# A change to a kernel

A Trainium2 kernel in Tile. Each change is traced through the code before it is run; then its result is given, and at the end why.

## The inputs

From the reference program:

~~~python
D_MODEL = 1024
BATCH = 1
SEQ = 512
DEPTH = 2
CHUNK = 64
N_A_LAYERS = DEPTH // 2
N_B_LAYERS = DEPTH - N_A_LAYERS
A_HEADS = 4
A_DV = D_MODEL // A_HEADS
A_DQK = A_DV // 2
A_QK_W = A_HEADS * A_DQK
A_V_W = A_HEADS * A_DV
A_PROJ = 2 * A_QK_W + 2 * A_V_W + 2 * A_HEADS
B_HEADS = 16
B_DH = D_MODEL // B_HEADS
B_KV_PROJ = 2 * D_MODEL + B_HEADS
Q_BLOCK = 128
D_FF = 4 * D_MODEL
EPS = 1e-6
kernel_name = "yoco_mlstm_fox_adaln_encoder"
_drawn_inputs = setup_inputs
def setup_inputs(seed: int = 0) -> dict:
    key = jax.random.key(seed)
    ks = jax.random.split(key, 17)
    f32 = jnp.float32
    nrm = lambda k, shape: jax.random.normal(k, shape, f32)
    d = D_MODEL
    return {
        "x": nrm(ks[0], (BATCH, SEQ, d)),
        "c": nrm(ks[1], (BATCH, d)),
        "ada_w": nrm(ks[2], (DEPTH, d, 6 * d)) * (0.5 * d ** -0.5),
        "ada_b": nrm(ks[3], (DEPTH, 6 * d)) * 0.02,
        "a_w_in": nrm(ks[4], (N_A_LAYERS, d, A_PROJ)) * d ** -0.5,
        "a_b_i": nrm(ks[5], (N_A_LAYERS, A_HEADS)) * 0.1,
        "a_b_f": jnp.linspace(3.0, 6.0, A_HEADS, dtype=f32)[None, :] + 0.1 * nrm(ks[6], (N_A_LAYERS, A_HEADS)),
        "a_head_gain": 1.0 + 0.02 * nrm(ks[7], (N_A_LAYERS, A_HEADS, A_DV)),
        "a_w_out": nrm(ks[8], (N_A_LAYERS, A_V_W, d)) * A_V_W ** -0.5,
        "kv_gain": 1.0 + 0.02 * nrm(ks[9], (d,)),
        "b_w_kv": nrm(ks[10], (d, B_KV_PROJ)) * d ** -0.5,
        "b_fg_bias": jnp.linspace(1.0, 5.0, B_HEADS, dtype=f32) + 0.1 * nrm(ks[11], (B_HEADS,)),
        "b_w_q": nrm(ks[12], (N_B_LAYERS, d, d)) * d ** -0.5,
        "b_w_out": nrm(ks[13], (N_B_LAYERS, d, d)) * d ** -0.5,
        "mlp_w1": nrm(ks[14], (DEPTH, d, D_FF)) * d ** -0.5,
        "mlp_w2": nrm(ks[15], (DEPTH, D_FF, d)) * D_FF ** -0.5,
        "final_gain": 1.0 + 0.02 * nrm(ks[16], (d,)),
    }
def setup_inputs(seed=0):
    import zlib
    import numpy as np
    out = dict(_drawn_inputs(seed))
    spreads = {}
    factors = {'a_b_i': 8.0, 'a_head_gain': 8.0, 'kv_gain': 8.0, 'final_gain': 2.857}
    for name, (base, spread) in spreads.items():
        noise = np.random.default_rng([zlib.crc32(name.encode()), seed]).standard_normal(out[name].shape)
        drawn = base * np.exp(spread * noise) if base else spread * noise
        out[name] = __import__('jax').numpy.asarray(drawn.astype(out[name].dtype))
    for name, factor in factors.items():
        out[name] = (out[name] * factor).astype(out[name].dtype)
    return out
~~~

## The kernel

This version passes the check below.

~~~python
from contextlib import ExitStack
import concourse.bass as bass
import concourse.tile as tile
from concourse import mybir
from concourse._compat import with_exitstack
from concourse.masks import make_identity
F32 = mybir.dt.float32
F32R = mybir.dt.float32r
BF16 = mybir.dt.bfloat16
AF = mybir.ActivationFunctionType
ALU = mybir.AluOpType
AX = mybir.AxisListType
P = 128
D = 1024
S = 512
NJ = D // P
NT = S // P
EPS = 1e-6
HA, DQK, DV = 4, 128, 256
HB, DH = 16, 64
QSCALE = DQK ** -0.5
KSCALE = DH ** -0.5
NEG = -1.0e30
GSLOT = 2 * (DV + 2)
FILL = [(2, 2, 2, 2)] * 6 + [(0, 1, 1, 1), (1, 1, 1, 0)]
MID = 4
RATES = (1.0, 3.2, 1.05)
C_ADAB, C_HG, C_KV, C_FG, C_C, C_GA, C_GB = 0, 96, 104, 112, 120, 128, 129
N_COLS = 130
SH1, SC1, G1, SH2, SC2, G2 = range(6)
FULL = slice(0, S)
HALF = [slice(0, 256), slice(256, 512)]
@with_exitstack
def tile_encoder(ctx: ExitStack, tc, x, cols, sel, adaw0, adaw, win, wga, woa, wkv, wgb, wq, wob, w1, w2, out):
    nc = tc.nc
    mm = nc.tensor.matmul
    act = nc.scalar.activation
    dve = nc.vector
    stt = nc.vector.scalar_tensor_tensor
    const = ctx.enter_context(tc.tile_pool(name="const", bufs=1))
    xp = ctx.enter_context(tc.tile_pool(name="xp", bufs=NJ))
    wrp = ctx.enter_context(tc.tile_pool(name="wrp", bufs=4))
    wlp = ctx.enter_context(tc.tile_pool(name="wlp", bufs=5))
    whp = ctx.enter_context(tc.tile_pool(name="whp", bufs=5))
    gp = ctx.enter_context(tc.tile_pool(name="gp", bufs=40))
    sm = ctx.enter_context(tc.tile_pool(name="sm", bufs=16))
    gw = ctx.enter_context(tc.tile_pool(name="gw", bufs=2))
    pp = ctx.enter_context(tc.tile_pool(name="pp", bufs=1, space=bass.MemoryType.PSUM))
    cnt = [0]
    def nm(s):
        cnt[0] += 1
        return f"{s}_{cnt[0]}"
    def slot(dt=F32, n=S, name="g", tag="g"):
        if tag == "g":
            return gp.tile([P, GSLOT], dt, name=nm(name), tag="g")[:, :n]
        return gp.tile([P, S], dt, name=nm(name), tag=tag, bufs=8)[:, :n]
    def temp(name="t"):
        return gp.tile([P, 256], F32, name=nm(name), tag="t", bufs=8)
    def small(n, name="s"):
        return sm.tile([P, 16], F32, name=nm(name), tag="s")[:, :n]
    turn = [0]
    def bank(name, tag):
        return pp.tile([P, S], F32, name=nm(name), tag=tag, bufs={"A": 4, "B": 3, "C": 1}[tag])
    def flip():
        turn[0] ^= 1
        return ("AAAA", "BBBC")[turn[0]]
    nc.scalar.preload_act_table_set("natural_log_exp_and_others")
    col = const.tile([P, N_COLS], F32, name="col")
    nc.sync.dma_start(col, cols)
    xt = [xp.tile([P, S], F32, name=f"x{j}", tag="x") for j in range(NJ)]
    def colv(i, n=1, p0=0, p1=P):
        return col[p0:p1, i:i + n]
    cond = const.tile([P, NJ], F32, name="cond")
    act(cond, colv(C_C, NJ), AF.Exp, scale=-1.0)
    dve.tensor_scalar(cond, cond, 1.0, None, ALU.add)
    dve.reciprocal(cond, cond)
    dve.tensor_tensor(cond, cond, colv(C_C, NJ), op=ALU.mult)
    condb = slot(n=32 * NJ, name="condb").rearrange("p (j o) -> p j o", o=32)
    dve.tensor_copy(condb, cond.rearrange("p (j o) -> p j o", o=1).broadcast_to([P, NJ, 32]))
    ident = const.tile([P, P], F32, name="ident")
    make_identity(nc, ident)
    identb = const.tile([P, P], BF16, name="identb")
    dve.tensor_copy(identb, ident)
    ones_d = const.tile([P, P], F32, name="ones_d")
    nc.gpsimd.memset(ones_d, 1.0 / D)
    ones32 = const.tile([P, 32], F32, name="ones32")
    nc.gpsimd.memset(ones32, 1.0)
    maskb = const.tile([P, P], BF16, name="maskb")
    nc.gpsimd.memset(maskb, 0.0)
    nc.gpsimd.affine_select(maskb, maskb, pattern=[[-1, P]], compare_op=ALU.is_ge, fill=NEG, base=0, channel_multiplier=1)
    eps = const.tile([P, 1], F32, name="eps")
    nc.gpsimd.memset(eps, EPS)
    one = const.tile([P, 1], F32, name="one")
    nc.gpsimd.memset(one, 1.0)
    mod = [const.tile([P, 48], F32, name=f"mod{l}") for l in range(2)]
    omsc = [const.tile([P, 16], F32, name=f"omsc{l}") for l in range(2)]
    def modc(l, v, j):
        return mod[l][:, 8 * v + j:8 * v + j + 1]
    def raw_unit(ap):
        r = wrp.tile([P, 2, S], F32, name=nm("raw"), tag="raw")
        nc.sync.dma_start(r.rearrange("p a b -> p (a b)"), ap)
        return r
    def split(dst_hi, dst_lo, src):
        nc.scalar.copy(dst_hi, src)
        dve.tensor_tensor(dst_lo, src, dst_hi.bitcast(F32), op=ALU.subtract)
    def unit(ap, quiet=False):
        r = raw_unit(ap)
        lo = wlp.tile([P, 2, S], F32R, name=nm("wlo"), tag="wlo")
        hi = whp.tile([P, 2, S], F32R, name=nm("whi"), tag="whi")
        split(hi, lo, r)
        if not quiet:
            tick()
        return hi, lo
    def ada_rows(ps, n=P):
        rows = slot(name="adarow")[0:n]
        nc.scalar.copy(rows, ps[0:n])
        return rows
    def ada_cols(rows, n=P):
        tp = bank("adaT", "C")
        for b in range(4):
            nc.tensor.transpose(tp[:, b * n:(b + 1) * n], rows[:, b * P:(b + 1) * P], ident[0:n, 0:n])
        return tp
    def ada_first(q):
        ps = bank("ada", "C")
        for kp in range(4):
            u = raw_unit(adaw0[q, kp])
            for kk in range(2):
                k = 2 * kp + kk
                c = 32 * (k % 4)
                mm(ps[c:c + 32, :], condb[:, k, :], u[:, kk, :], start=k < 4, stop=k >= 4)
        tp = ada_cols(ada_rows(ps))
        t = small(4, "adat")
        dve.tensor_reduce(t, tp.rearrange("p (b c) -> p b c", c=P)[:, :, 0:P:32], axis=AX.X, op=ALU.add)
        j = 2 * q
        dve.tensor_tensor(mod[0][:, j:j + 2], t[:, 0:2], colv(C_ADAB + j, 2), op=ALU.add)
        stt(omsc[0][:, j:j + 2], t[:, 2:4], 1.0, colv(C_ADAB + 8 + j, 2), op0=ALU.add, op1=ALU.add)
    fill = []
    def ada_dve(l, vs):
        acc, st = {}, {}
        ng = 2 * len(vs)
        n = 32 * ng
        def step(g, kp):
            if kp == 0:
                acc[g] = gp.tile([P, S], F32, name=nm("adaacc"), tag="acc", bufs=4)
            q = 2 * (6 * l + vs[0] - 2) + g
            u = raw_unit(adaw[q // 4, q % 4, kp])
            for kk in range(2):
                k = 2 * kp + kk
                if k == 0:
                    dve.tensor_scalar(acc[g], u[:, kk], cond[:, k:k + 1], None, ALU.mult)
                else:
                    stt(acc[g], u[:, kk], cond[:, k:k + 1], acc[g], op0=ALU.mult, op1=ALU.add)
        def rows():
            ps = bank("ada", "C")
            last = mm(ps[n - 32:n, :], ones32, acc[ng - 1], start=True, stop=True)
            with tc.issue_after(last.ins):
                for g in range(ng - 1):
                    mm(ps[32 * g:32 * g + 32, :], ones32, acc[g], start=True, stop=True)
            st["rows"] = ada_rows(ps, n)
        def finish():
            tp = ada_cols(st["rows"], n)
            o = 8 * vs[0]
            dve.tensor_tensor(
                mod[l][:, o:o + 4 * ng].rearrange("p (c b) -> p c b", b=4),
                tp[:, 0:4 * n].rearrange("p (b q) -> p q b", q=n)[:, 0:n:32, :],
                colv(C_ADAB + 48 * l + o, 4 * ng).rearrange("p (c b) -> p c b", b=4), op=ALU.add)
            for v in vs:
                if v in (SC1, SC2):
                    o = 8 * (v // 3)
                    dve.tensor_scalar(omsc[l][:, o:o + 8], mod[l][:, 8 * v:8 * v + 8], 1.0, None, ALU.add)
        for g in range(ng):
            for kp in range(4):
                fill.append((l, vs[0], lambda g=g, kp=kp: step(g, kp)))
        fill.append((l, vs[0], rows))
        fill.append((l, vs[0], finish))
    rate = [0.0, 0.0]
    def tick():
        rate[1] += rate[0]
        while rate[1] >= 1.0 and fill:
            rate[1] -= 1.0
            fill.pop(0)[2]()
    def need(l, v):
        while fill and fill[0][:2] <= (l, v):
            fill.pop(0)[2]()
    def squares(js, sl, acc=None, add=None):
        new = temp if sl.stop - sl.start <= 256 else slot
        for j in js:
            sq = new(name="sq")
            act(sq, xt[j][:, sl], AF.Square)
            if acc is None:
                acc = sq
            else:
                (add or dve).tensor_tensor(acc, acc, sq, op=ALU.add)
        return acc
    def rstd(sl, acc, r=None):
        n = sl.stop - sl.start
        ps = bank("ms", "C")
        mm(ps[:, :n], ones_d, acc, start=True, stop=True)
        r = r if r is not None else (temp if n <= 256 else slot)(name="rstd")
        act(r, ps[:, :n], AF.Ln, bias=eps)
        act(r, r, AF.Exp, scale=-0.5)
        return r
    low = {}
    def squares_low():
        low["acc"] = squares(range(4), FULL, add=nc.gpsimd)
    def rstd_half(i, r=None):
        acc = squares(range(4, 8), HALF[i], low["acc"][:, HALF[i]])
        return rstd(HALF[i], acc, r)
    def modulated(l, vsh, osc, r, sl, hi, lo, js=range(NJ)):
        n = sl.stop - sl.start
        new = temp if n <= 256 else slot
        for j in js:
            w = new(name="w")
            stt(w, xt[j][:, sl], omsc[l][:, osc + j:osc + j + 1], r, op0=ALU.mult, op1=ALU.mult)
            sh = modc(l, vsh, j)
            act(hi[j][:, sl], w, AF.Identity, bias=sh)
            stt(lo[j][:, sl], w, sh, hi[j][:, sl].bitcast(F32), op0=ALU.add, op1=ALU.subtract)
    def prod3(us, ps, k, m, sl, rhi, rlo):
        wh, wl = us[k // 2]
        kk = k % 2
        c = slice(m * P, (m + 1) * P)
        mm(ps[:, sl], wh[:, kk, c], rlo[k][:, sl], start=k == 0, stop=False)
        mm(ps[:, sl], wl[:, kk, c], rhi[k][:, sl], start=False, stop=False)
        mm(ps[:, sl], wh[:, kk, c], rhi[k][:, sl], start=False, stop=k == NJ - 1)
    def gemm_a(aps, rhi, rlo, evac, halves=False, tag=None, between=None, us=None, mid=None, pre=None):
        us = us or (pre["us"] if pre else [])
        def step(ps, k, m, sl):
            prod3(us, ps, k, m, sl, rhi, rlo)
        sl = HALF[0] if halves else FULL
        tg = tag or flip()
        if mid:
            tg = tg.replace("C", "A")
        ps = [pre["ps"] if pre and m == 0 else bank("ga", tg[m]) for m in range(4)]
        for k in range(NJ):
            if mid and k == MID:
                mid()
            if len(us) <= k // 2:
                us.append(unit(aps[k // 2], halves))
            for m in range(4):
                if not (pre and m == 0 and k < pre["k"]):
                    step(ps[m], k, m, sl)
        for m in range(4):
            evac(m, ps[m], sl)
        if between:
            between()
        if halves:
            sl = HALF[1]
            tg = tag or flip()
            if between:
                for m in range(4):
                    p = bank("ga", tg[m])
                    for k in range(NJ):
                        step(p, k, m, sl)
                    evac(m, p, sl)
            else:
                ps = [bank("ga", tg[m]) for m in range(4)]
                for k in range(NJ):
                    for m in range(4):
                        step(ps[m], k, m, sl)
                for m in range(4):
                    evac(m, ps[m], sl)
    def gemm_b(aps, lhi, llo, evac, halves=False, tag=None, mid=None):
        tg = tag or flip()
        if mid:
            tg = tg.replace("C", "A")
        us = []
        for ts in ((0, 1), (2, 3)) if halves else (range(NT),):
            ps = {t: bank("gb", tg[t]) for t in ts}
            for k in range(NJ):
                if mid and k == MID and ts[0] == 0:
                    mid()
                if len(us) <= k // 2:
                    us.append(unit(aps[k // 2]))
                wh, wl = us[k // 2]
                kk = k % 2
                for t in ts:
                    c = slice(t * P, (t + 1) * P)
                    mm(ps[t], lhi[k][:, c], wl[:, kk], start=k == 0, stop=False)
                    mm(ps[t], llo[k][:, c], wh[:, kk], start=False, stop=False)
                    mm(ps[t], lhi[k][:, c], wh[:, kk], start=False, stop=k == NJ - 1)
            for t in ts:
                evac(t, ps[t])
    def gate_weights(wg, groups):
        G = whp.tile([P, NJ, P], F32R, name=nm("G"), tag="whi")
        nc.gpsimd.memset(G.bitcast(F32), 0.0)
        n = wg.shape[2]
        gr = gw.tile([P, NJ, 16], F32, name=nm("gr"), tag="gr")[:, :, :n]
        nc.sync.dma_start(gr, wg)
        for (c0, c1, o) in groups:
            nc.scalar.copy(G[:, :, o:o + c1 - c0], gr[:, :, c0:c1])
            dve.tensor_tensor(G[:, :, 64 + o:64 + o + c1 - c0], gr[:, :, c0:c1],
                              G[:, :, o:o + c1 - c0].bitcast(F32), op=ALU.subtract)
        return G
    def gates(G, rhi, rlo):
        ps = bank("gate", "B")
        for k in range(NJ):
            mm(ps, G[:, k], rlo[k], start=k == 0, stop=False)
            mm(ps, G[:, k], rhi[k], start=False, stop=k == NJ - 1)
        lo = slot(name="glo")
        nc.scalar.copy(lo[0:64], ps[64:128])
        return ps, lo
    def neg_logf_cumsum(z, n):
        a = slot(name="az")[0:n]
        act(a, z, AF.Abs)
        act(a, a, AF.Exp, scale=-1.0)
        act(a, a, AF.Ln, bias=one[0:n])
        b = slot(name="bz")[0:n]
        act(b, z, AF.Relu, scale=-1.0)
        dve.tensor_tensor(a, a, b, op=ALU.add)
        G = slot(name="G")[0:n]
        on = slot(name="on")[0:n]
        dve.memset(on, 1.0)
        dve.tensor_tensor_scan(G, on, a, 0.0, op0=ALU.mult, op1=ALU.add)
        return G, on
    def out_proj(l, w, yh, yl, between, pre=None):
        for gi in range(2):
            def ev(m, ps, sl, gi=gi):
                j = 4 * gi + m
                stt(xt[j][:, sl], ps[:, sl], modc(l, G1, j), xt[j][:, sl], op0=ALU.mult, op1=ALU.add)
            gemm_a([w[gi, i] for i in range(4)], yh, yl, ev, halves=gi == 1, between=between if gi == 1 else None,
                   pre=None if gi else pre)
            if gi == 0:
                squares_low()
    def mlstm(l, hhi, hlo, G0, uq, between):
        qh, ql, kh, kl = [], [], [], []
        def ev_q(m, ps, sl):
            qh.append(slot(F32R, name="qh", tag="qt"))
            ql.append(slot(F32R, name="ql", tag="qt"))
            act(qh[m], ps, AF.Copy, scale=QSCALE)
            stt(ql[m], ps, QSCALE, qh[m].bitcast(F32), op0=ALU.mult, op1=ALU.subtract)
        def ev_k(m, ps, sl):
            kh.append(slot(F32R, name="kh", tag="kt"))
            kl.append(slot(F32R, name="kl", tag="kt"))
            split(kh[m], kl[m], ps)
        gemm_a([win[0, i] for i in range(4)], hhi, hlo, ev_q, tag="AAAA", us=uq)
        psg, glo = gates(G0, hhi, hlo)
        zz = slot(name="zz")
        stt(zz[0:64], psg[0:64], colv(C_GA, 1, 0, 64), glo[0:64], op0=ALU.add, op1=ALU.add)
        G, on = neg_logf_cumsum(zz[32:36], 4)
        pk = slot(name="pk")
        dve.memset(pk[0:64], 0.0)
        g = pk[0:4]
        dve.tensor_tensor(g, zz[0:4], G, op=ALU.add)
        M = slot(name="M")[0:4]
        dve.tensor_tensor_scan(M, on[0:4], g, 0.0, op0=ALU.mult, op1=ALU.max)
        e = slot(name="e")[0:4]
        dve.tensor_tensor(e, G, M, op=ALU.subtract)
        act(pk[32:36], e, AF.Exp)
        mr = slot(F32R, name="mr")
        dve.memset(mr[0:64].bitcast(F32), 0.0)
        nc.scalar.copy(mr[0:4], M)
        dve.tensor_tensor(mr[32:36], M, mr[0:4].bitcast(F32), op=ALU.subtract)
        tp = bank("gT", "C")
        for t in range(NT):
            nc.tensor.transpose(tp[:, t * 64:(t + 1) * 64], pk[0:64, t * P:(t + 1) * P], ident[0:64, 0:64])
        gc = const.tile([P, NT, 64], F32, name="gc")
        nc.scalar.copy(gc.rearrange("p t c -> p (t c)"), tp[:, :NT * 64])
        gemm_a([win[1, i] for i in range(4)], hhi, hlo, ev_k, tag="AAAA")
        vh, vl, sig = {}, {}, {}
        def ev_v(c):
            def f(t, ps):
                a = slot(F32R, GSLOT, name="vh").rearrange("p (h d) -> p h d", h=2)
                b = slot(F32R, GSLOT, name="vl").rearrange("p (h d) -> p h d", h=2)
                vh[t, c], vl[t, c] = a, b
                split(a[:, :, :DV], b[:, :, :DV], ps.rearrange("p (h d) -> p h d", h=2))
                for dst, val in ((a, 1.0), (b, 0.0)):
                    nc.gpsimd.affine_select(dst[:, :, DV:DV + 2], a[:, :, 0:2].bitcast(F32), pattern=[[0, 2], [0, 2]],
                                            compare_op=ALU.is_gt, fill=val, base=-1, channel_multiplier=0)
            return f
        def ev_o(c):
            def f(t, ps):
                a, s = slot(name="oa"), slot(name="os")
                act(a, ps, AF.Abs)
                dve.tensor_scalar(s, ps, 0.0, None, ALU.min)
                act(a, a, AF.Exp, scale=-1.0)
                act(a, a, AF.Ln, bias=one)
                dve.tensor_tensor(s, s, a, op=ALU.subtract)
                act(s, s, AF.Exp)
                sig[t, c] = s
            return f
        A = {}
        def scores(h):
            mb = bank("mb", "C")
            mm(mb, selr[:, h], mr[0:64], start=True, stop=True)
            for grp in ((0,), (1,), (2, 3)):
                ps = bank("sT", "B")
                W = slot(name="W")
                o = 0
                offs = []
                for j in grp:
                    n = S - j * P
                    ks = slice(j * P, (j + 1) * P)
                    q = slice(j * P, S)
                    mm(ps[:, o:o + n], kh[h][:, ks], ql[h][:, q], start=True, stop=False)
                    mm(ps[:, o:o + n], kl[h][:, ks], qh[h][:, q], start=False, stop=False)
                    mm(ps[:, o:o + n], kh[h][:, ks], qh[h][:, q], start=False, stop=True)
                    act(W[:, o:o + n], mb[:, q], AF.Exp, bias=gc[:, j, h:h + 1], scale=-1.0)
                    nc.gpsimd.affine_select(W[:, o:o + P], W[:, o:o + P], pattern=[[1, P]],
                                            compare_op=ALU.is_ge, fill=0.0, base=0, channel_multiplier=-1)
                    offs.append((j, o))
                    o += n
                dve.tensor_tensor(W[:, :o], ps[:, :o], W[:, :o], op=ALU.mult)
                ah, al = slot(F32R, name="ah"), slot(F32R, name="al")
                split(ah[:, :o], al[:, :o], W[:, :o])
                for j, oo in offs:
                    A[h, j] = (ah, al, oo)
        def mix(h):
            c, hh = h // 2, h % 2
            Dn = small(NT, "Dn")
            sq = small(NT, "ss")
            for i in range(NT):
                ps = bank("num", "B")
                n = DV + 2
                for j in range(i + 1):
                    ah, al, o = A[h, j]
                    b = slice(o + (i - j) * P, o + (i - j + 1) * P)
                    mm(ps[:, :n], ah[:, b], vl[j, c][:, hh], start=j == 0, stop=False)
                    mm(ps[:, :n], al[:, b], vh[j, c][:, hh], start=False, stop=False)
                    mm(ps[:, :n], ah[:, b], vh[j, c][:, hh], start=False, stop=j == i)
                d = slice(hh * DV, (hh + 1) * DV)
                junk = temp(name="junk")
                act(junk, ps[:, :DV], AF.Square, accum_out=sq[:, i:i + 1])
                act(Dn[:, i:i + 1], ps[:, DV:DV + 1], AF.Abs)
                dve.tensor_tensor(sig[i, c][:, d], ps[:, :DV], sig[i, c][:, d], op=ALU.mult)
            dve.tensor_tensor(Dn, Dn, gc[:, :, 32 + h], op=ALU.max)
            dve.reciprocal(Dn, Dn)
            dve.tensor_tensor(sq, sq, Dn, op=ALU.mult)
            dve.tensor_tensor(sq, sq, Dn, op=ALU.mult)
            act(sq, sq, AF.Ln, scale=1.0 / DV, bias=eps)
            act(sq, sq, AF.Exp, scale=-0.5)
            dve.tensor_tensor(sq, sq, Dn, op=ALU.mult)
            for i in range(NT):
                d = slice(hh * DV, (hh + 1) * DV)
                dve.tensor_scalar(sig[i, c][:, d], sig[i, c][:, d], sq[:, i:i + 1], None, ALU.mult)
        yh, yl = [None] * NJ, [None] * NJ
        def ytrans(h):
            for f in range(2 * h, 2 * h + 2):
                ps = bank("yT", "C")
                b = slice((f % 4) * P, (f % 4 + 1) * P)
                for i in range(NT):
                    nc.tensor.transpose(ps[:, i * P:(i + 1) * P], sig[i, h // 2][:, b], ident)
                gn = colv(C_HG + f)
                yh[f], yl[f] = slot(F32R, name="yh", tag="kt"), slot(F32R, name="yl", tag="qt")
                act(yh[f], ps, AF.Copy, scale=gn)
                stt(yl[f], ps, gn, yh[f].bitcast(F32), op0=ALU.mult, op1=ALU.subtract)
        def vg(c):
            gemm_b([win[2 + c, i] for i in range(4)], hhi, hlo, ev_v(c), tag="AAAA", halves=c == 1)
        def og(c):
            gemm_b([win[4 + c, i] for i in range(4)], hhi, hlo, ev_o(c), tag="AAAA")
        vg(0)
        scores(0)
        scores(1)
        og(0)
        mix(0)
        scores(2)
        mix(1)
        scores(3)
        og(1)
        ytrans(0)
        ytrans(1)
        vg(1)
        mix(2)
        mix(3)
        ytrans(2)
        ytrans(3)
        need(l, G1)
        out_proj(l, woa, yh, yl, between)
    def fox(l, khi, klo, rs, mid, between):
        V = {}
        def ev_v(c):
            def f(t, ps):
                V[t, c] = slot(name="V")
                nc.scalar.copy(V[t, c], ps)
            return f
        gemm_b([wkv[2, i] for i in range(4)], khi, klo, ev_v(0), halves=True, mid=mid)
        gemm_b([wkv[3, i] for i in range(4)], khi, klo, ev_v(1))
        psg, glo = gates(gate_weights(wgb, [(0, 16, 0)]), khi, klo)
        zz = slot(name="zz")
        stt(zz[0:16], psg[0:16], colv(C_GB, 1, 0, 16), glo[0:16], op0=ALU.add, op1=ALU.add)
        G, _ = neg_logf_cumsum(zz[0:16], 16)
        Gh, Gl = slot(F32R, name="Gh"), slot(F32R, name="Gl")
        split(Gh[0:16], Gl[0:16], G)
        oh, ol = [None] * NJ, [None] * NJ
        KF, K1, Q1 = {}, {}, {}
        def ev_k(c):
            def f(m, ps, sl):
                KF[4 * c + m] = slot(name="kf")
                nc.scalar.copy(KF[4 * c + m], ps)
            return f
        hhi, hlo = pairs("h")
        for sl, r in zip(HALF, rs):
            modulated(l, SH1, 0, r, sl, hhi, hlo)
        for c in range(2):
            gemm_a([wkv[c, i] for i in range(4)], khi, klo, ev_k(c))
        def halves(a):
            return slice(64 * a, 64 * a + 64), slice(64 - 64 * a, 128 - 64 * a)
        K2 = [[slot(F32R, name="k2", tag="kt") for _ in range(2)] for _ in range(2)]
        Q2 = [[slot(F32R, name="q2", tag="qt") for _ in range(2)] for _ in range(2)]
        for b in range(2):
            for a in range(2):
                oth = halves(a)[1]
                dve.memset(K2[b][a][oth].bitcast(F32), 0.0)
                dve.memset(Q2[b][a][oth].bitcast(F32), 1.0)
        def kprep(pr, a):
            own, oth = halves(a)
            h = 2 * pr + a
            k1, k2 = slot(F32R, name="k1", tag="kt"), K2[pr % 2][a]
            nc.scalar.copy(k1[own], KF[pr][own])
            nc.sync.dma_start(k1[oth].bitcast(F32), k1[own].bitcast(F32))
            nc.gpsimd.tensor_tensor(k2[own], KF[pr][own], k1[own].bitcast(F32), op=ALU.subtract)
            o = oth.start
            nc.sync.dma_start(k2[o:o + 1].bitcast(F32), Gh[h:h + 1].bitcast(F32))
            nc.sync.dma_start(k2[o + 1:o + 2].bitcast(F32), Gl[h:h + 1].bitcast(F32))
            K1[h] = k1
        def qproj(pr):
            st = {}
            def prod(k):
                if k == 0:
                    st["w"] = [w.rearrange("p a b -> p (a b)").rearrange("p (k m) -> p k m", m=P) for w in unit(wq[pr])]
                    st["ps"] = bank("q", "B" if pr == 1 else "C")
                wh, wl = st["w"]
                ps = st["ps"]
                mm(ps, wh[:, k], hlo[k], start=k == 0, stop=False)
                mm(ps, wl[:, k], hhi[k], start=False, stop=False)
                mm(ps, wh[:, k], hhi[k], start=False, stop=k == NJ - 1)
                if k == NJ - 1:
                    qh, ql = slot(F32R, name="qh"), slot(F32R, name="ql")
                    act(qh, ps, AF.Copy, scale=KSCALE)
                    stt(ql, ps, KSCALE, qh.bitcast(F32), op0=ALU.mult, op1=ALU.subtract)
                    for a in range(2):
                        own, oth = halves(a)
                        q1, q2 = slot(F32R, name="q1", tag="qt"), Q2[pr % 2][a]
                        for dst, src in ((q1[own], qh), (q1[oth], ql), (q2[own], qh)):
                            nc.sync.dma_start(dst.bitcast(F32), src[own].bitcast(F32))
                        Q1[2 * pr + a] = q1
            return [lambda k=k: prod(k) for k in range(NJ)]
        pre = {"us": []}
        def outp(k):
            if k == 0:
                pre["ps"] = bank("ga", "C")
            if k % 2 == 0:
                pre["us"].append(unit(wob[0, k // 2]))
            prod3(pre["us"], pre["ps"], k, 0, FULL, oh, ol)
            pre["k"] = k + 1
        LG, PT, OT = {}, {}, {}
        def logits(pr, i):
            n = (i + 1) * P
            ts = slice(i * P, n)
            for a in range(2):
                h = 2 * pr + a
                ps = bank("lg", "A")
                mm(ps[:, :n], Q1[h][:, ts], K1[h][:, :n], start=True, stop=False)
                mm(ps[:, :n], Q2[pr % 2][a][:, ts], K2[pr % 2][a][:, :n], start=False, stop=False)
                mm(ps[:, ts], identb, maskb, start=False, stop=True)
                LG[a, i] = ps
        def softmax(pr, i):
            n = (i + 1) * P
            out = []
            for a in range(2):
                mx, dn = small(1, "mx"), small(1, "dn")
                ps = LG[a, i]
                dve.tensor_reduce(mx, ps[:, :n], axis=AX.X, op=ALU.max, negate=True)
                p = temp(name="p")[:, :n] if n <= 256 else slot(name="p", n=n)
                act(p, ps[:, :n], AF.Exp, bias=mx, accum_out=dn)
                dve.reciprocal(dn, dn)
                dve.tensor_scalar(p, p, dn, None, ALU.mult)
                out.append(p)
            return out
        def transposed(pr, i, p):
            n = (i + 1) * P
            for a in range(2):
                tp = bank("pT", "B")
                for j in range(i + 1):
                    nc.tensor.transpose(tp[:, j * P:(j + 1) * P], p[a][:, j * P:(j + 1) * P], ident)
                t = temp(name="pt") if n <= 256 else slot(name="pt")
                if a:
                    nc.scalar.copy(t[:, :n], tp[:, :n])
                else:
                    dve.tensor_copy(t[:, :n], tp[:, :n])
                PT[pr, i, a] = t
        def weighted(pr, i):
            if i == 0:
                OT[pr] = bank("oT", "B")
            oT = OT[pr]
            ts = slice(i * P, (i + 1) * P)
            for j in range(i + 1):
                for a in range(2):
                    h = 2 * pr + a
                    c = (h % 8) * DH
                    mm(oT[64 * a:64 * a + 64, ts], V[j, h // 8][:, c:c + DH], PT[pr, i, a][:, j * P:(j + 1) * P],
                       start=j == 0, stop=j == i)
            if i == NT - 1:
                oh[pr], ol[pr] = slot(F32R, name="oh"), slot(F32R, name="ol")
                split(oh[pr], ol[pr], oT)
        for pr in range(2):
            for a in range(2):
                kprep(pr, a)
        queue = [f for pr in range(NJ) for f in qproj(pr)]
        for _ in range(NJ):
            queue.pop(0)()
        steps = [(pr, i) for pr in range(NJ) for i in range(NT)]
        logits(*steps[0])
        logits(*steps[1])
        for _ in range(NJ):
            queue.pop(0)()
        queue += [lambda k=k: outp(k) for k in range(6)]
        ready = softmax(*steps[0])
        for n, (pr, i) in enumerate(steps):
            p = ready
            if n + 2 < len(steps):
                logits(*steps[n + 2])
            transposed(pr, i, p)
            if n + 1 < len(steps):
                ready = softmax(*steps[n + 1])
            for _ in range(FILL[pr][i]):
                queue.pop(0)()
            if n:
                weighted(*steps[n - 1])
            if i >= 2 and pr + 2 < NJ:
                kprep(pr + 2, i - 2)
        weighted(*steps[-1])
        out_proj(l, wob, oh, ol, between, pre)
    def mlp(l, hhi, hlo, mid, between):
        for c in range(4):
            uh, ul = [], []
            def ev1(m, ps, sl):
                r = temp(name="r") if sl.stop - sl.start <= 256 else slot(name="r")
                act(r, ps[:, sl], AF.Relu)
                dve.tensor_tensor(r, r, r, op=ALU.mult)
                split(cu[m][0][:, sl], cu[m][1][:, sl], r)
            for gi in range(2):
                tg = ("kt", "qt")[gi] if c % 2 == 0 else "g"
                cu = [(slot(F32R, name="uh", tag=tg), slot(F32R, name="ul", tag=tg)) for _ in range(4)]
                uh += [a for a, _ in cu]
                ul += [b for _, b in cu]
                gemm_a([w1[l, 2 * c + gi, i] for i in range(4)], hhi, hlo, ev1, halves=c == 0 and gi == 0, mid=mid if c == 0 and gi == 0 else None)
            need(l, G2)
            rate[0] = RATES[2]
            for gi in range(2):
                def ev2(m, ps, sl, gi=gi):
                    j = 4 * gi + m
                    stt(xt[j][:, sl], ps[:, sl], modc(l, G2, j), xt[j][:, sl], op0=ALU.mult, op1=ALU.add)
                gemm_a([w2[l, c, gi, i] for i in range(4)], uh, ul, ev2, halves=c == 3 and gi == 1, between=between if c == 3 and gi == 1 else None)
                if c == 3 and gi == 0:
                    squares_low()
    def pairs(name):
        return ([slot(F32R, name=name + "h") for _ in range(NJ)], [slot(F32R, name=name + "l") for _ in range(NJ)])
    hhi, hlo = pairs("h")
    uq = []
    for j in range(NJ):
        nc.sync.dma_start(xt[j], x[:, j])
    r0 = rstd(FULL, squares(range(NJ), FULL))
    for q in range(4):
        ada_first(q)
        if q == 1:
            G0 = gate_weights(wga, [(0, 4, 0), (4, 8, 32)])
        uq.append(unit(win[0, q]))
        modulated(0, SH1, 0, r0, FULL, hhi, hlo, js=(2 * q, 2 * q + 1))
    selr = slot(F32R, name="selr")[0:64].rearrange("p (h m) -> p h m", h=HA)
    seld = slot(name="seld")[0:64]
    nc.sync.dma_start(seld, sel)
    nc.scalar.copy(selr.rearrange("p h m -> p (h m)"), seld)
    for l, vs in ((0, (G1, SH2)), (0, (SC2,)), (0, (G2,)), (1, (SH1, SC1)), (1, (G1, SH2)), (1, (SC2, G2))):
        ada_dve(l, vs)
    rate[0] = RATES[0]
    def norm2(l):
        t = {}
        def half(i):
            if i == 0:
                need(l, SC2)
                t["h"] = pairs("h")
            modulated(l, SH2, 8, rstd_half(i), HALF[i], *t["h"])
        return t, half
    t, half = norm2(0)
    mlstm(0, hhi, hlo, G0, uq, lambda: half(0))
    rate[0] = RATES[1]
    rs = []
    kv = []
    def kvnorm(i):
        if i == 0:
            kv.append([slot(F32R, name="kvh", tag="kt") for _ in range(NJ)])
            kv.append([slot(F32R, name="kvl", tag="qt") for _ in range(NJ)])
        sl = HALF[i]
        r = slot(name="rs", n=256)
        rs.append(rstd_half(i, r))
        for j in range(NJ):
            w = temp(name="w")
            stt(w, xt[j][:, sl], colv(C_KV + j), r, op0=ALU.mult, op1=ALU.mult)
            split(kv[0][j][:, sl], kv[1][j][:, sl], w)
    mlp(0, *t["h"], lambda: half(1), lambda: kvnorm(0))
    need(1, G2)
    t, half2 = norm2(1)
    fox(1, *kv, rs, lambda: kvnorm(1), lambda: half2(0))
    rf = []
    def final(i):
        sl = HALF[i]
        for jp in range(4):
            w = slot(name="o")
            for e in range(2):
                j = 2 * jp + e
                stt(w[:, 256 * e:256 * e + 256], xt[j][:, sl], colv(C_FG + j), rf[i], op0=ALU.mult, op1=ALU.mult)
            (nc.sync, nc.scalar)[jp % 2].dma_start(out[:, 2 * jp:2 * jp + 2, sl], w.rearrange("p (e n) -> p e n", e=2))
    mlp(1, *t["h"], lambda: half2(1), lambda: rf.append(rstd_half(0)))
    rf.append(rstd_half(1))
    final(0)
    final(1)
def _units(w):
    import numpy as np
    k, n = w.shape
    a = w.reshape(k // 256, 2, P, n // S, S).transpose(3, 0, 2, 1, 4)
    return np.ascontiguousarray(a).reshape(n // S, k // 256, P, 2 * S)
def _cols(v):
    import numpy as np
    return np.ascontiguousarray(np.asarray(v).reshape(-1, P).T)
def kernel(x, c, ada_w, ada_b, a_w_in, a_b_i, a_b_f, a_head_gain, a_w_out,
           kv_gain, b_w_kv, b_fg_bias, b_w_q, b_w_out, mlp_w1, mlp_w2, final_gain):
    import numpy as np
    import concourse.bacc as _bacc
    import concourse.tile as _tile
    from concourse import mybir as _mybir
    from concourse.bass_utils import run_bass_kernel_spmd as _run
    n = np.asarray
    x, ada_w, ada_b, a_w_in, a_w_out = n(x), n(ada_w), n(ada_b), n(a_w_in), n(a_w_out)
    b_w_kv, b_w_q, b_w_out, mlp_w1, mlp_w2 = n(b_w_kv), n(b_w_q), n(b_w_out), n(mlp_w1), n(mlp_w2)
    f32 = np.float32
    gcols = np.zeros((P, 2), f32)
    gcols[0:4, 0] = n(a_b_i)[0]
    gcols[32:36, 0] = n(a_b_f)[0]
    gcols[0:16, 1] = n(b_fg_bias)
    cols = np.concatenate([_cols(ada_b[0]), _cols(ada_b[1]), _cols(n(a_head_gain)[0].reshape(-1)), _cols(kv_gain),
                           _cols(final_gain), _cols(n(c)[0]), gcols], axis=1)
    sel = np.zeros((64, HA, P), f32)
    for h in range(HA):
        sel[h, h] = 1.0
        sel[32 + h, h] = 1.0
    def gate_w(w):
        return np.ascontiguousarray(w.reshape(NJ, P, -1).transpose(1, 0, 2))
    arrays = {
        "x": np.ascontiguousarray(x[0].T.reshape(NJ, P, S).transpose(1, 0, 2)),
        "cols": np.ascontiguousarray(cols),
        "sel": sel.reshape(64, HA * P),
        "adaw0": _units(ada_w[0][:, :2048].reshape(D, 2, 4, 256).transpose(0, 2, 1, 3).reshape(D, 2048)),
        "adaw": np.concatenate([_units(ada_w[0][:, 2048:]), _units(ada_w[1])]).reshape(5, 4, 4, P, 2 * S),
        "win": _units(a_w_in[0][:, :3072]),
        "wga": gate_w(a_w_in[0][:, 3072:]),
        "woa": _units(a_w_out[0]),
        "wkv": _units(b_w_kv[:, :2048]),
        "wgb": gate_w(b_w_kv[:, 2048:]),
        "wq": np.ascontiguousarray(b_w_q[0].reshape(NJ, P, NJ, P).transpose(2, 1, 0, 3)).reshape(NJ, P, NJ * P),
        "wob": _units(b_w_out[0]),
        "w1": np.stack([_units(mlp_w1[l]) for l in range(2)]),
        "w2": np.stack([np.stack([_units(mlp_w2[l][1024 * i:1024 * (i + 1)]) for i in range(4)]) for l in range(2)]),
    }
    nc = _bacc.Bacc("TRN2", target_bir_lowering=False, num_devices=1)
    args, feed = [], {}
    for name, a in arrays.items():
        feed[f"in_{name}_dram"] = a
        args.append(nc.dram_tensor(f"in_{name}_dram", a.shape, _mybir.dt.from_np(a.dtype), kind="ExternalInput").ap())
    args.append(nc.dram_tensor("out_0_dram", (P, NJ, S), _mybir.dt.float32, kind="ExternalOutput").ap())
    with _tile.TileContext(nc) as tc:
        tile_encoder(tc, *args)
    r = _run(nc, [feed], core_ids=[0])
    got = np.asarray(r.results[0]["out_0_dram"])
    return np.ascontiguousarray(got.transpose(1, 0, 2).reshape(D, S).T).reshape(1, S, D)
~~~

## The check

Each version is built for the chip and then run in the instruction-level simulator with its race detector on. The run must end, and the outputs must be finite and agree with the reference within bounds. A version can fail by a data race, a semaphore race, a deadlock, NaN or inf, wrong values, a read of memory that it has not written, or a refusal by the build. The simulator fills memory that was never written with NaN and refuses most reads of bytes that still belong to an earlier tile. Tile gives a tile its slot at its first write; tiles of one tag take their slots in the order in which the code first writes them, while other ready work may be reordered; a deadlock over slots is found when the kernel is built.

## Change 1, to the kernel above

~~~diff
--- before.py
+++ after.py
@@ -24,7 +24,7 @@
 GSLOT = 2 * (DV + 2)
 FILL = [(2, 2, 2, 2)] * 6 + [(0, 1, 1, 1), (1, 1, 1, 0)]
 MID = 4
-RATES = (1.0, 3.2, 1.05)
+RATES = (0.0, 1.3, 1.8, 2.0, 1.05)
 C_ADAB, C_HG, C_KV, C_FG, C_C, C_GA, C_GB = 0, 96, 104, 112, 120, 128, 129
 N_COLS = 130
 SH1, SC1, G1, SH2, SC2, G2 = range(6)
@@ -39,7 +39,7 @@
     stt = nc.vector.scalar_tensor_tensor
     const = ctx.enter_context(tc.tile_pool(name="const", bufs=1))
     xp = ctx.enter_context(tc.tile_pool(name="xp", bufs=NJ))
-    wrp = ctx.enter_context(tc.tile_pool(name="wrp", bufs=4))
+    wrp = ctx.enter_context(tc.tile_pool(name="wrp", bufs=3))
     wlp = ctx.enter_context(tc.tile_pool(name="wlp", bufs=5))
     whp = ctx.enter_context(tc.tile_pool(name="whp", bufs=5))
     gp = ctx.enter_context(tc.tile_pool(name="gp", bufs=40))
@@ -123,11 +123,12 @@
     def ada_first(q):
         ps = bank("ada", "C")
         for kp in range(4):
-            u = raw_unit(adaw0[q, kp])
             for kk in range(2):
                 k = 2 * kp + kk
                 c = 32 * (k % 4)
-                mm(ps[c:c + 32, :], condb[:, k, :], u[:, kk, :], start=k < 4, stop=k >= 4)
+                u = slot(name="u", tag=("kt", "qt")[q % 2])
+                nc.sync.dma_start(u, adaw0[q, kp, :, kk * S:kk * S + S])
+                mm(ps[c:c + 32, :], condb[:, k, :], u, start=k < 4, stop=k >= 4)
         tp = ada_cols(ada_rows(ps))
         t = small(4, "adat")
         dve.tensor_reduce(t, tp.rearrange("p (b c) -> p b c", c=P)[:, :, 0:P:32], axis=AX.X, op=ALU.add)
@@ -143,13 +144,14 @@
             if kp == 0:
                 acc[g] = gp.tile([P, S], F32, name=nm("adaacc"), tag="acc", bufs=4)
             q = 2 * (6 * l + vs[0] - 2) + g
-            u = raw_unit(adaw[q // 4, q % 4, kp])
             for kk in range(2):
                 k = 2 * kp + kk
+                u = wrp.tile([P, S], F32, name=nm("araw"), tag="araw", bufs=2)
+                nc.sync.dma_start(u, adaw[q // 4, q % 4, kp, :, kk * S:kk * S + S])
                 if k == 0:
-                    dve.tensor_scalar(acc[g], u[:, kk], cond[:, k:k + 1], None, ALU.mult)
+                    dve.tensor_scalar(acc[g], u, cond[:, k:k + 1], None, ALU.mult)
                 else:
-                    stt(acc[g], u[:, kk], cond[:, k:k + 1], acc[g], op0=ALU.mult, op1=ALU.add)
+                    stt(acc[g], u, cond[:, k:k + 1], acc[g], op0=ALU.mult, op1=ALU.add)
         def rows():
             ps = bank("ada", "C")
             last = mm(ps[n - 32:n, :], ones32, acc[ng - 1], start=True, stop=True)
@@ -235,7 +237,7 @@
             if mid and k == MID:
                 mid()
             if len(us) <= k // 2:
-                us.append(unit(aps[k // 2], halves))
+                us.append(unit(aps[k // 2], mid is not None))
             for m in range(4):
                 if not (pre and m == 0 and k < pre["k"]):
                     step(ps[m], k, m, sl)
@@ -356,6 +358,7 @@
         gc = const.tile([P, NT, 64], F32, name="gc")
         nc.scalar.copy(gc.rearrange("p t c -> p (t c)"), tp[:, :NT * 64])
         gemm_a([win[1, i] for i in range(4)], hhi, hlo, ev_k, tag="AAAA")
+        rate[0] = RATES[1]
         vh, vl, sig = {}, {}, {}
         def ev_v(c):
             def f(t, ps):
@@ -464,6 +467,7 @@
         ytrans(2)
         ytrans(3)
         need(l, G1)
+        rate[0] = RATES[2]
         out_proj(l, woa, yh, yl, between)
     def fox(l, khi, klo, rs, mid, between):
         V = {}
@@ -635,7 +639,7 @@
                 ul += [b for _, b in cu]
                 gemm_a([w1[l, 2 * c + gi, i] for i in range(4)], hhi, hlo, ev1, halves=c == 0 and gi == 0, mid=mid if c == 0 and gi == 0 else None)
             need(l, G2)
-            rate[0] = RATES[2]
+            rate[0] = RATES[4]
             for gi in range(2):
                 def ev2(m, ps, sl, gi=gi):
                     j = 4 * gi + m
@@ -673,7 +677,7 @@
         return t, half
     t, half = norm2(0)
     mlstm(0, hhi, hlo, G0, uq, lambda: half(0))
-    rate[0] = RATES[1]
+    rate[0] = RATES[3]
     rs = []
     kv = []
     def kvnorm(i):
~~~

### Trace

1. Hunks, in order.
 - `RATES` goes from three entries to five.
 - `wrp` drops from 4 to 3 bufs (tag "raw", 4096 B per partition each).
 - `ada_first` loads 512-column pieces into tags "kt"/"qt" instead of "raw".
 - `step` in `ada_dve` loads 512-column pieces into new tag "araw", 2 bufs.
 - `gemm_a`: `quiet` becomes `mid is not None` instead of `halves`.
 - `mlstm` sets `rate[0] = RATES[1]` after the k product, and `RATES[2]` before `out_proj`.
 - `mlp` uses `RATES[4]`.
 - The line after the `mlstm` call uses `RATES[3]`.

2. Space and indices. "raw" is 3 x 4096 = 12288 B and "araw" is 2 x 2048 = 4096 B, 16384 B together, equal to the former 4 x 4096. Indices 0 to 4 all exist. `adaw0[q, kp, :, kk * S:kk * S + S]` is [128, 512], the same bytes as `u[:, kk, :]`. This closes.

3. `ada_first` and its tags. Trip q=0 writes eight "kt" tiles, q=1 eight "qt", q=2 "kt" again, q=3 "qt". Each tile has one reader, its `mm`, so q=2 gets slots once q=0's matmuls finish. Later `ev_q` takes eight "qt" tiles after q=3's matmuls, and nothing in q=3 waits for `ev_q`. The operands are fp32 in SBUF, `u` written by DMA before the read. The four column groups are in different quadrants, where the Trainium skill's PSUM page clears written-bits separately, and their flags are unchanged. This closes.

4. `step` and "araw". The DMA writes `u`, one Vector instruction reads it, and two slots rotate. `acc[g]` has four slots; a later group's `acc` waits only for the earlier `rows`. Units no longer share a tag with these loads. This closes locally, but where `rows` lands depends on the rates, which must be counted.

5. Fill list numbering, with 4·ng steps, then `rows`, then `finish`:
 - (0; G1,SH2): 1-16, rows 17, finish 18.
 - (0; SC2): 19-26, rows 27, finish 28.
 - (0; G2): 29-36, rows 37, finish 38.
 - (1; SH1,SC1): 39-54, rows 55, finish 56.
 - The next groups end at 74 and 92.

6. Why the position matters. `rows` takes `bank("ada", "C")`, and C has one slot. `flip()` alternates "BBBC", "AAAA", starting with "BBBC". In a "BBBC" `gemm_a`, product m=3 is first written in C at k=0 and holds it until its evacuation. A `rows` popped at k≥2 there must wait for that evacuation. Question: can that wait close a circle?

7. Ticks in `mlstm`. The k product has four ticks at 0.0. Then `vg(0)`, `og(0)`, `og(1)`, `vg(1)` give 16 ticks at 1.3, or 20.8: 20 pops. Tick 14 (18.2) pops rows 17 and finish 18, inside `vg(1)`, whose tag is "AAAA". The earlier C user, `yT`, has completed readers. `need(l, G1)` finds key (0,4) and pops nothing. No circle here.

8. `out_proj`, rate 1.8. gi=0 is flip 1, "BBBC": 22.6, 24.4, 26.2, 28.0. The tick at k=6 pops rows 27, and finish 28 as well if rounding does not leave the sum just short. C is held by m=3. Its `ev` is a single `stt` into `xt[j]`, with no new slot, and reads G1 columns 16-19 of `mod[0]`, while `finish` writes columns 32-39. These do not overlap, so m=3 drains, C frees and `rows` runs. The circle stays open here because `ev` takes no "g" slot.

9. gi=1 is flip 2, "AAAA". It has `mid` None, so it now ticks: 29.8, 31.6, 33.4, 35.2, all steps of the G2 group. Its second half is flip 3, without units. `need(0, SC2)` pops nothing since the head is (0,5).

10. `mlp(0)`, rate 2.0. c=0 gi=0 has `mid`, so it is quiet; flips 4 and 5. gi=1 is flip 6, "AAAA": 37.2, 39.2, 41.2, 43.2. Rows 37 at k=0 and finish 38 at k=2 meet a free C. `need(0, G2)` pops nothing. The rate becomes 1.05.

11. The w2 products of c=0: flip 7 "BBBC" gives 44.25, 45.3, 46.35, 47.4; flip 8 "AAAA" gives 48.45, 49.5, 50.55, 51.6. All pops are steps.

12. c=1 gi=0 is flip 9, "BBBC": 52.65 (pop 52), 53.7 (53), 54.75 (54), 55.8 (55). The tick at k=6 pops item 55, which is `rows`. The fraction .8 is far from any rounding doubt.

13. Follow that `rows`. C belongs to the w1 product m=3, written since k=0. `rows` writes `ps` in C, then `ada_rows` does `rows = slot(name="adarow")[0:n]` and copies `ps`: the first write of a "g" tile. After k=7 comes `ev1`. With c=1 and full width, `r = ... slot(name="r")` is also tag "g", and `act(r, ps[:, sl], AF.Relu)` is its first write, later in the code than adarow. Tiles of one tag are first written in code order, so:
 - the `r` of m=3 cannot be written before adarow;
 - adarow cannot be written before the `rows` matmuls;
 - those matmuls need C;
 - C is released only after `act(r, ps...)` of m=3 has read it.
 The circle is closed. Forty "g" slots do not help, because order rather than count blocks it. Reordering other ready work does not help either, as every link is a tag order, a slot release or a data dependency.

14. Does the same reading condemn the passing version? Its rates give 20 pops by the end of `mlstm` and 24 after `out_proj` gi=0, where gi=1 was quiet. `need(0, SC2)` brings 28, then 3.2 per tick in flip 6 gives 31, 34, 37, 40: rows 37 in "AAAA". At 1.05 from 40.8, flip 7 ends at 45.0, flip 8 at 49.2, flip 9 at 53.4, and flip 10 ("AAAA") goes 54.45, 55.5. Its rows 55 falls in "AAAA", with C free. Rows 73 falls in flip 14 and rows 91 in flip 18, both "AAAA". The reading agrees with that version passing, and the change moves item 55 one product earlier.

15. Remaining places. The new ticks in the last w2 product meet whatever remains of the list, and `need(1, G2)` still precedes the layer 1 norm. No unwritten operand or illegal access appears in these hunks.

16. Weighing. The loads, space and operands all close. The certain fault is the circle between the single C bank and the "g" tag order at c=1, gi=0, k=6 of `mlp(0)`. It holds on every schedule and is met while the kernel is built, before any value exists. The forecast is a deadlock over slots.

Verdict before the run: it deadlocks (chance of passing: 6 in 100).

### Result

The version deadlocked.

~~~text
DeadlockException: Deadlock detected!
Tile adaacc_706_3530 (needed by I-3533, InstTensorScalarPtr from kernel.py::152) is waiting for a slot of tag 'acc' of pool 'gp' (bufs=4); all of that tag's slots are held by adaacc_579_2856, adaacc_594_2941, adaacc_623_3110, adaacc_648_3263.
Tile araw_712_3567 (needed by I-3568, InstDMACopy from kernel.py::150) is waiting for a slot of tag 'araw' of pool 'wrp' (bufs=2); all of that tag's slots are held by araw_707_3531, araw_708_3534.
Tile ada_681_3424 (needed by I-3425, InstMatmult from kernel.py::157) is waiting for a slot of tag 'C' of pool 'pp' (bufs=1); all of that tag's slots are held by ga_662_3309.
Tile whi_762_3856 (needed by I-3857, InstTensorCopy from kernel.py::104) is waiting for a slot of tag 'whi' of pool 'whp' (bufs=5); all of that tag's slots are held by whi_731_3666, whi_737_3703, whi_742_3739, whi_747_3775, whi_756_3819.
Tile raw_787_3977 (needed by I-3978, InstDMACopy from kernel.py::101) is waiting for a slot of tag 'raw' of pool 'wrp' (bufs=3); all of that tag's slots are held by raw_760_3853, raw_765_3889, raw_770_3925.
If the tiles on a line above must be live at the same time, raise bufs= for their tag or give some of them another tag.
  line 764, in kernel: with _tile.TileContext(nc) as tc:
~~~

## Trying a fix

Step 13 found it: ada_681 is item 55's `rows`, waiting for C behind ga_662, the w1 product's m=3. The names between them match step 12's three pops. The waits on acc, araw, whi and raw follow. The repair must take `adarow` out of tag "g".

~~~diff
--- before.py
+++ after.py
@@ -113,5 +113,5 @@
         return hi, lo
     def ada_rows(ps, n=P):
-        rows = slot(name="adarow")[0:n]
+        rows = gp.tile([P, S], F32, name=nm("adarow"), tag="acc", bufs=4)[0:n]
         nc.scalar.copy(rows, ps[0:n])
         return rows
~~~

With `adarow` in "acc", the `r` of m=3 no longer waits for it, so C drains. No space is added. The risk is the four-slot tag: `adarow` needs a slot that the preceding matmuls free, and it leaves after the transposes of `finish`, popped before the next group's steps. By the recount, rows 73 and 91 still meet "AAAA" products, and the list empties before layer 1. A pass is expected, short of an unseen second fault. Chance of passing: 88 in 100.

The patched version passed the check.

The run confirms that the circle is gone; it was not run on a chip. "The repair must take `adarow` out of tag "g"" is too strong: a rate that puts item 55 in an "AAAA" product also avoids the circle. The patch cures the fault for the check and keeps all of change 1. It gives up an "acc" slot while `adarow` lives, and the rows of `ada_first` move there too.

## Why change 1 failed

The deciding rule, first writes of one tag in code order, comes from the check's text; the message prints only the C link, and the "g" link is read from the code and borne out by the patch, which changes only the tag of `adarow`. Before the change the rates protected these lines: the list reached only 53.4 by the end of this product, so item 55 met a free C in the next one.

On a chip. The build stops while the instructions are being ordered, so no program exists and nothing reaches a chip.

The trace in hindsight. The forecast was right. Steps 12 and 13 decided it, and both hold.

Step 8's rounding doubt is harmless, since that product's evacuation takes no "g" slot before C drains.

No second fault showed: the patched version passed with the rates of change 1 unaltered.

To carry over. When a change moves work that is popped inside a product, by its rate or otherwise, recount which product each popped bank request lands in. Check whether that product holds every bank of the tag and frees each only through a tile that comes, in the code, after a tile of the same tag which the popped work writes from its bank.
